# A change to a kernel

A Trainium2 kernel in Tile. Each change is traced through the code before it is run; then its result is given, and at the end why.

## The inputs

From the reference program:

~~~python
D_MODEL = 1024
BATCH = 1
SEQ = 256
DEPTH = 2
D_MIX = D_MODEL
HEAD_DIM = 64
M_WIDTH = D_MIX // 2
M_HEAD_DIM = 128
M_HEADS = M_WIDTH // M_HEAD_DIM
M_CHUNK = 64
CONV_W = 4
B_WIDTH = D_MIX // 4
B_HEADS = B_WIDTH // HEAD_DIM
MOBA_BLOCK = 256
MOBA_TOPK = 3
N_WIDTH = D_MIX // 4
N_HEADS = N_WIDTH // HEAD_DIM
CMP_LEN = 32
CMP_STRIDE = 16
CMP_HIDDEN = 128
SEL_BLOCK = 64
SEL_TOPK = 16
WINDOW = 512
Q_BLOCK = 64
D_FF = 4 * D_MODEL
ROPE_THETA = 500000.0
ROT_DIM = HEAD_DIM // 4
NORM_EPS = 1e-6
NEG = -1e30
BIG = 1e9
SPLITS = ((M_WIDTH,) * 4 + (M_HEADS, M_HEADS)
          + (B_WIDTH,) * 3
          + (N_WIDTH,) + (HEAD_DIM,) * 6
          + (3 * N_HEADS,))
D_IN = sum(SPLITS)
SPLIT_POINTS = tuple(int(v) for v in np.cumsum(SPLITS)[:-1])
GRID_W = 64
CTX_LEN = 256
N_MIXERS = 2
N_HEADS_2 = 8
N_KV_HEADS = 2
HEAD_DIM_2 = D_MODEL // N_HEADS_2
KV_REP = N_HEADS_2 // N_KV_HEADS
QKV_DIM = (N_HEADS_2 + 2 * N_KV_HEADS) * HEAD_DIM_2
Q_BLOCK_2 = 128
N_MOD = 6
def setup_inputs(seed=0):
    out = dict(first_inputs(seed))
    for name, value in second_inputs(seed + 1).items():
        if name != "x":
            out[name + "_2"] = value
    return out
def setup_inputs(seed=0):
    import zlib
    import numpy as np
    out = dict(_drawn_inputs(seed))
    spreads = {}
    factors = {'m_norm': 5.06,
     'moba_qk_norm': 8.0,
     'nsa_q_norm': 8.0,
     'nsa_k_norm': 8.0,
     'cmp_pe': 8.0,
     'norm_mix': 3.067,
     'ctx_2': 4.45,
     'norm1_gain_2': 8.0,
     'norm2_gain_2': 8.0,
     'q_norm_gain_2': 8.0,
     'k_norm_gain_2': 8.0,
     'attn_sinks_2': 8.0}
    for name, (base, spread) in spreads.items():
        noise = np.random.default_rng([zlib.crc32(name.encode()), seed]).standard_normal(out[name].shape)
        drawn = base * np.exp(spread * noise) if base else spread * noise
        out[name] = __import__('jax').numpy.asarray(drawn.astype(out[name].dtype))
    for name, factor in factors.items():
        out[name] = (out[name] * factor).astype(out[name].dtype)
    return out
~~~

## The kernel

This version passes the check below. Parts that the changes do not touch are left out, as marked.

~~~python
import math
from contextlib import ExitStack
import numpy as np
import concourse.bass as bass
import concourse.tile as tile
from concourse import mybir
from concourse._compat import with_exitstack
F32 = mybir.dt.float32
F32R = mybir.dt.float32r
U32 = mybir.dt.uint32
AF = mybir.ActivationFunctionType
ALU = mybir.AluOpType
AX = mybir.AxisListType
P = 128
S = 256
D = 1024
KC = 8
EPS = 1e-6
NEG = -1e30
NT = 16
class Side:
    def __init__(self, w, parts, pm, pt, t8, t2, sfx):
        self.w, self.parts, self.pm, self.pt, self.t8, self.t2, self.sfx = w, parts, pm, pt, t8, t2, sfx
class Net:
    def __init__(self, ctx, tc, io):
        self.tc, self.nc, self.io = tc, tc.nc, io
        self.cst = ctx.enter_context(tc.tile_pool(name="cst", bufs=1))
        self.sb = ctx.enter_context(tc.tile_pool(name="sb", bufs=1))
        self.ps = ctx.enter_context(tc.tile_pool(name="ps", bufs=1, space=bass.MemoryType.PSUM))
        self.dr = ctx.enter_context(tc.tile_pool(name="dr", bufs=1, space=bass.MemoryType.DRAM))
        self.bufs = {"w": 4, "ws": 4, "wb": 3, "b8": 5, "k8": 7, "k4": 4, "k2": 6, "b2": 2}
        self.pbufs = {"A": 2, "B": 2, "C": 4}
        self.uid = 0
        self.fg = Side("w", True, "C", "A", "k8", "k2", "f")
        self.bg = Side("wb", False, "B", "B", "b8", "b2", "b")
        self.consts()
    def t(self, tag, shape, dtype=F32, bufs=None):
        self.uid += 1
        return self.sb.tile(list(shape), dtype, tag=tag, name=f"{tag}_{self.uid}", bufs=bufs or self.bufs[tag])
    def p(self, tag, shape):
        self.uid += 1
        return self.ps.tile(list(shape), F32, tag=tag, name=f"ps{tag}_{self.uid}", bufs=self.pbufs[tag])
    def load(self, tag, shape, src, bufs=None):
        r = self.t(tag, shape, bufs=bufs)
        self.nc.sync.dma_start(r, src)
        return r
    def const(self, name, shape, src=None):
        r = self.cst.tile(list(shape), F32, tag=name, name="c_" + name)
        self.nc.sync.dma_start(r, self.io[name] if src is None else src)
        return r
    def consts(self):
        nc, io = self.nc, self.io
        self.ident = self.const("ident", [P, P])
        self.iota = self.const("iota", [P, P])
        self.mask_q = self.const("mask_q", [P, P])
        self.mask_k = self.const("mask_k", [P, P])
        self.mask_c = self.const("mask_c", [P, 2, 15])
        self.valid = self.const("valid", [P, 2])
        self.rope1 = self.const("rope1", [P, 2, 2, 8])
        self.rope2 = self.const("rope2", [P, 2, 2, P])
        self.neghalf = self.cst.tile([P, 16], F32, tag="neghalf", name="neghalf")
        nc.vector.memset(self.neghalf, -0.5)
        self.ones4 = self.cst.tile([4, S], F32, tag="ones4", name="ones4")
        nc.vector.memset(self.ones4, 1.0)
        self.cone = self.cst.tile([P, 1], F32, tag="cone", name="cone")
        nc.vector.memset(self.cone, 1.0)
    def rsqrt(self, ss, n, m, sfx):
        nc = self.nc
        cols = ss.shape[1]
        v = self.t("rsv" + sfx, [P, 16], bufs=2)
        r = self.t("rsr" + sfx, [P, 16], bufs=2)
        nc.vector.tensor_scalar(v[:m, :cols], ss, 1.0 / n, EPS, ALU.mult, ALU.add)
        nc.gpsimd.tensor_tensor(r[:m, :cols], v[:m, :cols], self.neghalf[:m, :cols], op=ALU.pow)
        return r[:m, :cols]
    def norm_T(self, sd, xt, scale, bias=None, dst=None):
        nc = self.nc
        ss = self.t("nss" + sd.sfx, [P, 2], bufs=2)
        xn = self.t(sd.t8, [P, 2, D])
        for b in range(2):
            nc.scalar.activation(xn[:, b], xt[:, b], AF.Square, accum_out=ss[:, b:b + 1])
        rs = self.rsqrt(ss, D, P, sd.sfx)
        for b in range(2):
            nc.vector.tensor_scalar(xn[:, b], xt[:, b], rs[:, b:b + 1], None, ALU.mult)
        if dst is None:
            tl = [self.t(sd.t8, [P, KC, S], F32R if sd.parts else F32) for _ in range(2 if sd.parts else 1)]
            dst = lambda k: (tl[0][:, k], tl[1][:, k] if sd.parts else None)
        for kp in range(KC // 2):
            pt = self.p(sd.pt, [P, 2, S])
            for j in range(2):
                for b in range(2):
                    nc.tensor.transpose(pt[:, j, b * P:(b + 1) * P], xn[:, b, (2 * kp + j) * P:(2 * kp + j + 1) * P], self.ident)
            for j in range(2):
                k = 2 * kp + j
                hi, lo = dst(k)
                sc = scale[:, k:k + 1]
                if bias is None:
                    nc.scalar.activation(hi, pt[:, j], AF.Copy, scale=sc)
                    nc.vector.scalar_tensor_tensor(lo, pt[:, j], sc, hi.bitcast(F32), ALU.mult, ALU.subtract)
                elif lo is None:
                    nc.scalar.activation(hi, pt[:, j], AF.Identity, bias=bias[:, k:k + 1], scale=sc)
                else:
                    y = self.t(sd.t2, [P, S])
                    nc.vector.tensor_scalar(y, pt[:, j], sc, bias[:, k:k + 1], ALU.mult, ALU.add)
                    self.split(hi, lo, y)
        def hT(k, b=None):
            return tuple(t if t is None or b is None else t[:, b * P:(b + 1) * P] for t in dst(k))
        return hT
    def split(self, hi, lo, src):
        self.nc.scalar.copy(hi, src)
        self.nc.vector.tensor_sub(lo, src, hi.bitcast(F32))
    def weights(self, sd, src, n=512):
        r = 1024 // n
        for i in range(src.shape[1] // r):
            raw = self.load(sd.w, [P, r, n], src[:, r * i:r * i + r, :])
            if not sd.parts:
                for j in range(r):
                    yield r * i + j, (raw[:, j], None)
                continue
            hi, lo = self.t("ws", [P, r, n], F32R), self.t("ws", [P, r, n], F32R)
            self.split(hi, lo, raw)
            for j in range(r):
                yield r * i + j, (hi[:, j], lo[:, j])
    def mac(self, out, a, b, first, last):
        (ah, al), (bh, bl) = a, b
        if bl is None:
            self.nc.tensor.matmul(out, ah, bh, start=first, stop=last)
            return
        self.nc.tensor.matmul(out, ah, bh, start=first, stop=False)
        self.nc.tensor.matmul(out, ah, bl, start=False, stop=False)
        self.nc.tensor.matmul(out, al, bh, start=False, stop=last)
    def tok(self, sd, src, hT, n=512, nk=KC):
        pk = [self.p(sd.pm, [P, n]) for _ in range(2)]
        for k, w in self.weights(sd, src, n):
            for b in range(2):
                self.mac(pk[b], hT(k, b), w, k == 0, k == nk - 1)
        return pk
    @staticmethod
    def cut(f, a, b):
        return tuple(None if t is None else t[:, a:b] for t in f)
    def block1(self, l, x):
        nc, io, sd = self.nc, self.io, self.fg
        cols = self.load("cols", [P, 2, KC], io["norm1"][l], bufs=2)
        hT = self.norm_T(sd, x, cols[:, 0])
# ... lines 144 to 155 left out
        cb = self.t("k2", [P, 32, 16])
# ... lines 157 to 192 left out
        nc.scalar.activation(em, em, AF.Exp, scale=-1.0)
# ... lines 194 to 265 left out
        sq = self.t("k4", [P, 2, 4, 128])
# ... lines 267 to 280 left out
        sq = self.t(sd.t8, [P, 2, 16, 64])
# ... lines 282 to 291 left out
        rt = self.t("k4", [P, 4, 2, 16, 8])
# ... lines 293 to 333 left out
        vc = self.t("vc", [16, 64], bufs=1)
# ... lines 335 to 347 left out
        def q_of(g, h):
            o = 64 * (h % 2)
            return (qkT[o:o + 64, h // 2] if g == 0 else qkT[o:o + 64, 4 + h // 2])
        def k_of(g, h):
            o = 64 * (h % 2)
            return qkT[o:o + 64, (2 + h // 2, 6, 7)[g]]
        sc = 64 ** -0.5
        PT = []
# ... lines 356 to 406 left out
        nc.scalar.activation(Pc, Pc, AF.Exp, scale=sc)
# ... lines 408 to 413 left out
        for h2 in range(2):
# ... lines 415 to 418 left out
            nc.vector.tensor_copy(PcT[0:15, 2 * h2:2 * h2 + 2], pt[0:15])
        def pv(o, v0, v1, pg, h, first, last):
            nc.tensor.matmul(o, v0, pg[:, h, 0:256], start=first, stop=False)
            nc.tensor.matmul(o[:, P:S], v1, pg[:, h, 256:384], start=False, stop=last)
        for kc in range(4):
            po = self.p(sd.pm, [P, S])
            for j in range(2):
                o = po[64 * j:64 * j + 64]
                if kc < 2:
                    h = 2 * kc + j
                    pv(o, bv[:, 0, h], bv[:, 1, h], PT[0], h, True, True)
                else:
                    h = 2 * (kc - 2) + j
                    nc.tensor.matmul(o, vc[0:15], PcT[0:15, h], start=True, stop=False)
                    pv(o, vsw[:, 0, 0], vsw[:, 1, 0], PT[1], h, False, False)
                    pv(o, vsw[:, 0, 1], vsw[:, 1, 1], PT[2], h, False, True)
            self.split(mh[:, 4 + kc], ml[:, 4 + kc], po)
        for n in range(2):
            pks = self.tok(sd, io["w_out"][l, n], lambda k, b: (mh[:, k, b * P:(b + 1) * P], ml[:, k, b * P:(b + 1) * P]))
            for b in range(2):
                xs = x[:, b, 512 * n:512 * n + 512]
                nc.vector.tensor_add(xs, xs, pks[b])
        hT = self.norm_T(sd, x, cols[:, 1])
        pk = [self.p(sd.pm, [P, 512]) for _ in range(4)]
        for c in range(8):
            uh, ul = self.t("k4", [P, 4, S], F32R), self.t("k4", [P, 4, S], F32R)
            for fp in range(2):
                pu = [self.p(sd.pt, [P, S]) for _ in range(2)]
                for k, w in self.weights(sd, io["w_ff1"][l, 2 * c + fp], 256):
                    for j in range(2):
                        self.mac(pu[j], self.cut(w, j * P, (j + 1) * P), hT(k), k == 0, k == KC - 1)
                for j in range(2):
                    f = 2 * fp + j
                    r = self.t("k2", [P, S])
                    nc.vector.tensor_scalar(r, pu[j], 0.0, None, ALU.max)
                    nc.scalar.activation(uh[:, f], r, AF.Square)
                    nc.gpsimd.tensor_mul(r, r, r)
                    nc.vector.tensor_sub(ul[:, f], r, uh[:, f].bitcast(F32))
            for n in range(2):
                for k, w in self.weights(sd, io["w_ff2"][l, c, n]):
                    for b in range(2):
                        o = slice(b * P, (b + 1) * P)
                        self.mac(pk[2 * n + b], (uh[:, k, o], ul[:, k, o]), w, c == 0 and k == 0, c == 7 and k == 3)
        for n in range(2):
            for b in range(2):
                xs = x[:, b, 512 * n:512 * n + 512]
                nc.vector.tensor_add(xs, xs, pk[2 * n + b])
    def ada(self, l):
        nc, io = self.nc, self.io
        last = l == 1
        cb = [self.load("kv", [P, D], io[n].partition_broadcast(P), bufs=2) for n in ("c", "c_ctx")]
        for t in cb:
            nc.scalar.activation(t, t, AF.Silu)
        mod = self.t("mod", [P, 2, 48], bufs=2)
        ab = self.load("adab", [P, 48], io["ada_b"][l], bufs=1)
        gn = self.load("gn", [P, 2, KC], io["norm2"][l], bufs=2)
        self.mod = mod
        for f in range(48):
            w = self.load("wb", [P, D], io["ada_w"][l, f])
            for s in range(2):
                if last and s == 1 and f >= 16:
                    continue
                junk = self.t("b2", [P, D], mybir.dt.bfloat16)
                nc.vector.scalar_tensor_tensor(junk, w, 1.0, cb[s], ALU.mult, ALU.mult, accum_out=mod[:, s, f:f + 1])
            yield
        for s in range(2):
            m = 16 if last and s == 1 else 48
            nc.vector.tensor_add(mod[:, s, 0:m], mod[:, s, 0:m], ab[:, 0:m])
            for j, g in ((8, 0), (32, 1)):
                if j < m:
                    nc.vector.scalar_tensor_tensor(mod[:, s, j:j + 8], mod[:, s, j:j + 8], 1.0, gn[:, g], ALU.add, ALU.mult)
    def gate(self, sd, col, n):
        nc = self.nc
        pg = self.p(sd.pt, [P, 4, P])
        for j in range(4):
            nc.tensor.matmul(pg[:, j], col[:, 4 * n + j:4 * n + j + 1].to_broadcast([P, P]), self.ident, start=True, stop=True)
        g = self.t(sd.t2, [P, 512])
        nc.scalar.copy(g, pg.rearrange("p j d -> p (j d)"))
        return g
    def qkv(self, sd, l, hT, rope, want_q=True):
        nc, io = self.nc, self.io
        h0 = 0 if want_q else 8
        nh = 10 - h0
        qs = [self.t(sd.t8, [P, nh, P]) for _ in range(2)]
        kv = self.t("kv", [P, 2, 2, S], bufs=2)
        kT, v = kv[:, 0], kv[:, 1].rearrange("p b (g d) -> p b g d", d=P)
        gq = self.load("qkg", [P, 2, P], io["qk_gain"][l].partition_broadcast(P), bufs=1)
        for n in range(0 if want_q else 2, 3):
            pks = self.tok(sd, io["w_qkv"][l, n], hT)
            for b in range(2):
                pk = pks[b].rearrange("p (a d) -> p a d", d=P)
                if n < 2:
                    nc.scalar.copy(qs[b][:, 4 * n:4 * n + 4], pk)
                else:
                    nc.scalar.copy(qs[b][:, 8 - h0:10 - h0], pk[:, 0:2])
                    nc.vector.tensor_copy(v[:, b], pk[:, 2:4])
        qT = self.t(sd.t8, [P, 8, S]) if want_q else None
        sq = self.t(sd.t8, [P, nh, P])
        for b in range(2):
            q = qs[b]
            nc.scalar.activation(sq, q, AF.Square)
            ss = self.t("qss" + sd.sfx, [P, 10], bufs=2)
            nc.vector.tensor_reduce(ss[:, 0:nh], sq, AX.X, ALU.add)
            rs = self.rsqrt(ss[:, 0:nh], P, P, sd.sfx)
            nc.vector.tensor_mul(q, q, rs[:, :, None].to_broadcast([P, nh, P]))
            if want_q:
                nc.vector.tensor_mul(q[:, 0:8], q[:, 0:8], gq[:, 0, None].to_broadcast([P, 8, P]))
            nc.vector.tensor_mul(q[:, nh - 2:nh], q[:, nh - 2:nh], gq[:, 1, None].to_broadcast([P, 2, P]))
            if rope:
                qv = q.rearrange("p n (a h f) -> p n a h f", a=2, h=2)
                tv = sq.rearrange("p n (a h f) -> p n a h f", a=2, h=2)
                sn = self.rope2[:, b, 1].rearrange("p (a h f) -> p a h f", a=2, h=2)
                for a in range(2):
                    for h in range(2):
                        nc.vector.tensor_mul(tv[:, :, a, h], qv[:, :, a, 1 - h], sn[:, a, h, None, :].rearrange("p x f -> p x f").to_broadcast([P, nh, 32]))
                nc.vector.tensor_mul(q, q, self.rope2[:, b, 0, None].to_broadcast([P, nh, P]))
                nc.vector.tensor_add(q, q, sq)
        for j in range(nh // 2):
            pt = self.p(sd.pt, [P, 2, S])
            for i in range(2):
                for b in range(2):
                    nc.tensor.transpose(pt[:, i, b * P:(b + 1) * P], qs[b][:, 2 * j + i], self.ident)
            dst = kT if j == nh // 2 - 1 else qT[:, 2 * j:2 * j + 2]
            if j % 2:
                nc.scalar.copy(dst, pt)
            else:
                nc.vector.tensor_copy(dst, pt)
        return qT, kT, v
    def attention(self, sd, qT, segs, sink=None, window=False):
        nc = self.nc
        sc = P ** -0.5
        ns = 2 * len(segs)
        nk = P * ns
        tl = [self.t(sd.t8, [P, 8, S], F32R if sd.parts else F32) for _ in range(2 if sd.parts else 1)]
        for h in range(8):
            g = h // 4
            PT = self.t("k4" if sd.parts else sd.t2, [P, ns, 2, P])
            for b in range(2):
                pS = self.p(sd.pm, [P, nk])
                for i, (kT, _) in enumerate(segs):
                    nc.tensor.matmul(pS[:, i * S:(i + 1) * S], qT[:, h, b * P:(b + 1) * P], kT[:, g], start=True, stop=True)
                if window:
                    o = S + (1 - b) * P
                    nc.vector.tensor_add(pS[:, o:o + P], pS[:, o:o + P], (self.mask_q, self.mask_k)[b])
                mx = self.t("amx" + sd.sfx, [P, 1], bufs=3)
                sm = self.t("asm" + sd.sfx, [P, 2], bufs=3)
                nc.vector.tensor_reduce(mx, pS, AX.X, ALU.max)
                if sink is None:
                    nc.vector.tensor_scalar(mx, mx, -sc, None, ALU.mult)
                else:
                    nc.vector.tensor_scalar(mx, mx, sc, sink[:, h:h + 1], ALU.mult, ALU.max)
                    nc.vector.tensor_scalar(mx, mx, -1.0, None, ALU.mult)
                Pm = self.t(sd.t2, [P, nk])
                nc.scalar.activation(Pm, pS, AF.Exp, bias=mx, scale=sc, accum_out=sm[:, 0:1])
                if sink is not None:
                    nc.scalar.activation(sm[:, 1:2], sink[:, h:h + 1], AF.Exp, bias=mx)
                    nc.vector.tensor_add(sm[:, 0:1], sm[:, 0:1], sm[:, 1:2])
                nc.vector.reciprocal(sm[:, 0:1], sm[:, 0:1])
                nc.vector.tensor_scalar(Pm, Pm, sm[:, 0:1], None, ALU.mult)
                pt = self.p(sd.pt, [P, ns, P])
                for i in range(ns):
                    nc.tensor.transpose(pt[:, i], Pm[:, i * P:(i + 1) * P], self.ident)
                if b:
                    nc.scalar.copy(PT[:, :, b], pt)
                else:
                    nc.vector.tensor_copy(PT[:, :, b], pt)
            po = self.p(sd.pm, [P, S])
            for i in range(ns):
                nc.tensor.matmul(po, segs[i // 2][1][:, i % 2, g], PT[:, i].rearrange("p b t -> p (b t)"), start=i == 0, stop=i == ns - 1)
            if sd.parts:
                self.split(tl[0][:, h], tl[1][:, h], po)
            else:
                nc.scalar.copy(tl[0][:, h], po)
        return lambda k, b: tuple(None if t is None else t[:, k, b * P:(b + 1) * P] for t in (tl + [None])[:2])
    def attn_out(self, sd, l, oT, gcol, xt):
        nc = self.nc
        for n in range(2):
            g = self.gate(sd, gcol, n)
            pks = self.tok(sd, self.io["w_o"][l, n], oT)
            for b in range(2):
                t = self.t(sd.t2, [P, 512])
                nc.vector.tensor_mul(t, pks[b], g)
                xs = xt[:, b, 512 * n:512 * n + 512]
                nc.vector.tensor_add(xs, xs, t)
    def top16(self, v, iu, src, tmp):
        nc = self.nc
        nc.vector.max(out=v[:, 0:8], in_=src)
        nc.vector.max_index(out=iu[:, 0:8], in_max=v[:, 0:8], in_values=src)
        nc.vector.match_replace(out=tmp, in_to_replace=v[:, 0:8], in_values=src, imm_value=-3e38)
        nc.vector.max(out=v[:, 8:16], in_=tmp)
        nc.vector.max_index(out=iu[:, 8:16], in_max=v[:, 8:16], in_values=tmp)
    def route(self, sd, l, hT):
        nc, io = self.nc, self.io
        sk = self.load("sk", [P, 2, P], io["sub_keys"][l], bufs=1)
        qT = [self.t(sd.t8, [P, 8, S]) for _ in range(2)]
        for n in range(8):
            po = [self.p(sd.pm, [P, S]) for _ in range(2)]
            for k, w in self.weights(sd, io["w_q"][l, n], 256):
                for f in range(2):
                    self.mac(po[f], self.cut(w, f * P, (f + 1) * P), hT(k), k == 0, k == KC - 1)
            for f in range(2):
                nc.scalar.copy(qT[n // 4][:, 2 * (n % 4) + f], po[f])
        ss = []
        for b in range(2):
            s = self.t(sd.t8, [P, 16, P])
            for q in range(4):
                pS = self.p(sd.pm, [P, 4, P])
                for j in range(4):
                    hh = 4 * q + j
                    nc.tensor.matmul(pS[:, j], qT[hh // 8][:, hh % 8, b * P:(b + 1) * P], sk[:, hh % 2], start=True, stop=True)
                nc.scalar.copy(s[:, 4 * q:4 * q + 4], pS)
            ss.append(s)
        out = []
        for s in ss:
            room = self.t(sd.t8, [P, 2048])
            def cut(a, n, k, dtype=F32):
                r = room[:, a:a + n]
                return (r if dtype is F32 else r.bitcast(dtype)).rearrange("p (h k) -> p h k", k=k)
            v, iu, fi = cut(0, 256, 16), cut(256, 256, 16, U32), cut(512, 256, 16)
            ts, pu = cut(768, 128, 16), cut(896, 128, 16, U32)
            pi, pf = cut(1024, 128, 16, U32), cut(1152, 128, 16)
            sel = room[:, 1280:1664].rearrange("p (c h k) -> p c h k", c=3, k=16)
            gz = room[:, 1664:1672]
            for hh in range(16):
                tmp = self.t(sd.t2, [P, P])
                self.top16(v[:, hh], iu[:, hh], s[:, hh], tmp)
            nc.vector.tensor_copy(fi, iu)
            cand = self.t(sd.t8, [P, 8, 16, 16])
            for h in range(8):
                nc.vector.tensor_tensor(cand[:, h], v[:, 2 * h, :, None].to_broadcast([P, 16, 16]),
                                        v[:, 2 * h + 1, None, :].to_broadcast([P, 16, 16]), op=ALU.add)
            for h in range(8):
                tmp = self.t(sd.t2, [P, S])
                self.top16(ts[:, h], pu[:, h], cand[:, h].rearrange("p a b -> p (a b)"), tmp)
            eq = self.t(sd.t8, [P, 8, 16, 16])
            for half in range(2):
                if half == 0:
                    nc.vector.tensor_scalar(pi, pu, 4, None, ALU.logical_shift_right)
                else:
                    nc.vector.tensor_scalar(pi, pu, 15, None, ALU.bitwise_and)
                nc.vector.tensor_copy(pf, pi)
                for h in range(8):
                    nc.vector.tensor_tensor(eq[:, h], pf[:, h, :, None].to_broadcast([P, 16, 16]),
                                            self.iota[:, None, 0:16].to_broadcast([P, 16, 16]), op=ALU.is_equal)
                    nc.vector.tensor_mul(eq[:, h], eq[:, h], fi[:, 2 * h + half, None, :].to_broadcast([P, 16, 16]))
                nc.vector.tensor_reduce(sel[:, half], eq, AX.X, ALU.add)
            gs = sel[:, 2]
            nc.vector.tensor_sub(gs, ts, ts[:, :, 0:1].to_broadcast([P, 8, 16]))
            nc.scalar.activation(gs, gs, AF.Exp)
            nc.vector.tensor_reduce(gz, gs, AX.X, ALU.add)
            nc.vector.reciprocal(gz, gz)
            nc.vector.tensor_mul(gs, gs, gz[:, :, None].to_broadcast([P, 8, 16]))
            pt = self.p(sd.pt, [P, 3, P])
            for j in range(3):
                nc.tensor.transpose(pt[:, j], sel[:, j].rearrange("p h k -> p (h k)"), self.ident)
            R = self.t("R", [P, 3, P], bufs=2)
            nc.scalar.copy(R, pt)
            out.append(R)
        return out
    def spread(self, sd, R, Gd, nb0):
        nc = self.nc
        for b, r in enumerate(R):
            for q in range(P // NT):
                st = self.t(sd.t8, [P, P, NT])
                for m in range(NT // 4):
                    pG = self.p(sd.pm, [P, 4, P])
                    for j in range(4):
                        n = q * NT + 4 * m + j
                        if j % 2 == 0:
                            E2 = self.t(sd.t2, [P, 2, 2, P])
                        E = E2[:, j % 2]
                        nc.vector.tensor_scalar(E[:, 0], self.iota, r[:, 0, n:n + 1], None, ALU.is_equal)
                        nc.vector.tensor_scalar(E[:, 1], self.iota, r[:, 1, n:n + 1], r[:, 2, n:n + 1], ALU.is_equal, ALU.mult)
                        nc.tensor.matmul(pG[:, j], E[:, 0], E[:, 1], start=True, stop=True)
                    nc.scalar.copy(st[:, :, 4 * m:4 * m + 4], pG.rearrange("p n e -> p e n"))
                nc.sync.dma_start(Gd[:, nb0 + b * (P // NT) + q], st)
    def experts(self, l, hs, N, Gd, side):
        nc, io = self.nc, self.io
        nb = N // NT
        wide = N == 512
        if wide:
            acc = [self.t("k8", [P, 2, D]) for _ in range(2)]
        else:
            pv = [self.p("C", [P, 512]) for _ in range(4)]
        for c in range(32):
            G = self.t("k8" if c % 2 else "b8", [P, nb, 4, NT])
            nc.sync.dma_start(G, Gd[:, :, 4 * c:4 * c + 4])
            for tp in range(2):
                W, V = [], []
                for j in range(2):
                    t4 = 2 * tp + j
                    e = 4 * c + t4
                    if t4 % 2 == 0 and side is not None:
                        next(side, None)
                    raw = self.load("w", [P, KC, P], io["u"][l, e])
                    uh, ul = self.t("ws", [P, KC, P], F32R), self.t("ws", [P, KC, P], F32R)
                    self.split(uh, ul, raw)
                    raw = self.load("wb", [P, D], io["v"][l, e])
                    vs = self.t("k8", [P, 2, D], F32R)
                    self.split(vs[:, 0], vs[:, 1], raw)
                    pA = self.p("A", [P, N])
                    for k in range(KC):
                        self.mac(pA, (uh[:, k], ul[:, k]), hs(k), k == 0, k == KC - 1)
                    ge = self.t("k2", [P, N])
                    nc.scalar.activation(ge, pA, AF.Gelu_apprx_tanh)
                    g3 = ge.rearrange("p (n t) -> p n t", t=NT)
                    nc.vector.tensor_mul(g3, g3, G[:, :, t4])
                    ws = self.t("k4", [P, 2, N], F32R)
                    self.split(ws[:, 0], ws[:, 1], ge)
                    W.append(ws)
                    V.append(vs)
                for b in range(N // P):
                    for d in range(2):
                        po = self.p("C", [P, 512]) if wide else pv[2 * b + d]
                        for j in range(2):
                            self.mac(po, tuple(W[j][:, i, b * P:(b + 1) * P] for i in range(2)),
                                     tuple(V[j][:, i, 512 * d:512 * d + 512] for i in range(2)),
                                     j == 0 and (wide or c + tp == 0), j == 1 and (wide or c * 2 + tp == 63))
                        if wide:
                            a = acc[b // 2][:, b % 2, 512 * d:512 * d + 512]
                            if c + tp == 0:
                                nc.vector.tensor_copy(a, po)
                            else:
                                nc.vector.tensor_add(a, a, po)
        if side is not None:
            for _ in side:
                pass
        for d in range(2):
            for b in range(N // P):
                yield b, d, acc[b // 2][:, b % 2, 512 * d:512 * d + 512] if wide else pv[2 * b + d]
    def add_gated(self, sd, xt, b, d, y, g):
        nc = self.nc
        t = self.t("k2", [P, 512])
        nc.vector.tensor_mul(t, y, g)
        xs = xt[:, b, 512 * d:512 * d + 512]
        nc.vector.tensor_add(xs, xs, t)
    def block2(self, x):
        nc, io, fg, bg = self.nc, self.io, self.fg, self.bg
        Gd = [self.dr.tile([P, n, P, NT], F32, tag=f"G{n}", name=f"G{n}") for n in (32, 16)]
        xcd = self.dr.tile([P, 2, D], F32, tag="xcd", name="xcd")
        def col(mod, s, j):
            return mod[:, s, 8 * j:8 * j + 8]
        for _ in self.ada(0):
            pass
        mod = self.mod
        xc = self.t("b8", [P, 2, D])
        nc.sync.dma_start(xc, io["ctx"].rearrange("(b p) d -> p b d", p=P))
        hT = self.norm_T(bg, xc, col(mod, 1, 1), col(mod, 1, 0))
        qT, kTc, vc = self.qkv(bg, 0, hT, False)
        oT = self.attention(bg, qT, [(kTc, vc)])
        self.attn_out(bg, 0, oT, col(mod, 1, 2), xc)
        hc = self.norm_T(bg, xc, col(mod, 1, 4), col(mod, 1, 3))
        nc.sync.dma_start(xcd, xc)
        self.spread(bg, self.route(bg, 0, hc), Gd[0], 16)
        hT = self.norm_T(fg, x, col(mod, 0, 1), col(mod, 0, 0))
        qT, kT, v = self.qkv(fg, 0, hT, True)
        oT = self.attention(fg, qT, [(kTc, vc), (kT, v)])
        self.attn_out(fg, 0, oT, col(mod, 0, 2), x)
        hs = [self.t("b8", [P, 4, 512], F32R) for _ in range(4)]
        def hs0(k):
            return hs[k // 4][:, k % 4], hs[2 + k // 4][:, k % 4]
        hT = self.norm_T(fg, x, col(mod, 0, 4), col(mod, 0, 3), lambda k: tuple(t[:, 0:S] for t in hs0(k)))
        for k in range(KC):
            self.split(*(t[:, S:512] for t in hs0(k)), hc(k)[0])
        self.spread(fg, self.route(fg, 0, hT), Gd[0], 0)
        ada = self.ada(1)
        y = list(self.experts(0, hs0, 512, Gd[0], ada))
        mod1 = self.mod
        xc = self.t("b8", [P, 2, D])
        nc.sync.dma_start(xc, xcd)
        gates = {}
        for b, d, a in y:
            if b % 2 == 0:
                gates[b] = self.gate(fg, col(mod, b // 2, 5), d)
            self.add_gated(fg, (x, xc)[b // 2], b % 2, d, a, gates[b - b % 2])
        mod = mod1
        hT = self.norm_T(fg, x, col(mod, 0, 1), col(mod, 0, 0))
        hc = self.norm_T(bg, xc, col(mod, 1, 1), col(mod, 1, 0))
        qT, kT, v = self.qkv(fg, 1, hT, True)
        _, kTc, vc = self.qkv(bg, 1, hc, False, False)
        sink = self.load("sink", [P, 8], io["sinks"].partition_broadcast(P), bufs=1)
        oT = self.attention(fg, qT, [(kTc, vc), (kT, v)], sink, True)
        self.attn_out(fg, 1, oT, col(mod, 0, 2), x)
        hs1 = [self.t("b8", [P, KC, S], F32R) for _ in range(2)]
        hT = self.norm_T(fg, x, col(mod, 0, 4), col(mod, 0, 3), lambda k: (hs1[0][:, k], hs1[1][:, k]))
        self.spread(fg, self.route(fg, 1, hT), Gd[1], 0)
        for b, d, a in self.experts(1, lambda k: (hs1[0][:, k], hs1[1][:, k]), S, Gd[1], None):
            if b == 0:
                g = self.gate(fg, col(mod, 0, 5), d)
            self.add_gated(fg, x, b, d, a, g)
def _rows(w):
    s = w.shape
    return np.ascontiguousarray(np.moveaxis(w.reshape(s[:-2] + (s[-2] // P, P, s[-1])), -3, -2))
def _tiles(w, c=512):
    s = w.shape
    n = s[-1] // c
    r = w.reshape(s[:-2] + (s[-2] // P, P, n, c))
    r = np.moveaxis(r, -2, -4)
    return np.ascontiguousarray(np.moveaxis(r, -3, -2))
def _cols(v):
    s = v.shape
    return np.ascontiguousarray(np.moveaxis(v.reshape(s[:-1] + (s[-1] // P, P)), -2, -1))
def layout(i):
    f = np.float32
# ... lines 823 to 831 left out
    slots = [mg[:, 0]] * 4 + [mg[:, 1]] * 4 + [nq] * 4 + [nk[:, 1]] * 2 + [nk[:, 2]] * 2
# ... lines 833 to 841 left out
    a["c"] = i["c_2"].reshape(D)
    a["c_ctx"] = i["c_ctx_2"]
    a["ctx"] = i["ctx_2"][0]
    a["ada_w"] = np.ascontiguousarray(i["ada_w_2"].transpose(0, 2, 1)).reshape(2, 48, P, D)
    a["ada_b"] = np.ascontiguousarray(i["ada_b_2"].reshape(2, 48, P).transpose(0, 2, 1))
    a["norm2"] = np.ascontiguousarray(np.stack([_cols(i["norm1_gain_2"]), _cols(i["norm2_gain_2"])], 2))
    a["w_qkv"] = _tiles(i["w_qkv_2"])
    a["qk_gain"] = np.ascontiguousarray(np.stack([i["q_norm_gain_2"], i["k_norm_gain_2"]], 1))
# ... lines 850 to 852 left out
    a["sub_keys"] = np.ascontiguousarray(i["peer_sub_keys_2"].transpose(0, 3, 1, 2))
    a["u"] = np.ascontiguousarray(i["peer_u_2"].reshape(2, P, P, KC, P).transpose(0, 2, 4, 3, 1))
    a["v"] = np.ascontiguousarray(i["peer_v_2"].reshape(2, P, P, D).transpose(0, 2, 1, 3))
    r = np.arange(P)
    a["ident"] = np.eye(P, dtype=f)
    a["iota"] = np.broadcast_to(r.astype(f), (P, P)).copy()
    a["mask_q"] = np.where(r[None, :] <= r[:, None], 0.0, NEG).astype(f)
    a["mask_k"] = np.ascontiguousarray(a["mask_q"].T)
# ... lines 861 to 864 left out
    ang = t.astype(f)[:, :, None] * inv.astype(f)
    half = 64
    inv2 = (f(10000.0) ** (-np.arange(0, half, 2, dtype=f) / f(half))).astype(f)
    ax = np.stack([t // 64, t % 64], -1).astype(f)
    ang2 = ax[..., None] * inv2
    co, si = np.cos(ang2).astype(f), np.sin(ang2).astype(f)
    a["rope2"] = np.ascontiguousarray(np.stack([np.stack([co, co], 3), np.stack([-si, si], 3)], 2).reshape(P, 2, 2, P))
    a["rope1"] = np.ascontiguousarray(np.stack([np.cos(ang), np.sin(ang)], 2).astype(f))
    return a
@with_exitstack
def tile_two_blocks(ctx: ExitStack, tc: tile.TileContext, io: dict, out: bass.AP):
    net = Net(ctx, tc, io)
    x = net.cst.tile([P, 2, D], F32, tag="x", name="x")
    tc.nc.sync.dma_start(x, io["x"].rearrange("(b p) d -> p b d", p=P))
    for l in range(2):
        net.block1(l, x)
    net.block2(x)
    tc.nc.sync.dma_start(out[0].rearrange("(b p) d -> p b d", p=P), x)
def kernel(**inputs):
    import concourse.bacc as bacc
    from concourse.bass_utils import run_bass_kernel_spmd
    nc = bacc.Bacc("TRN2", target_bir_lowering=False, num_devices=1)
    inputs = {n: np.asarray(v) for n, v in inputs.items()}
    arrays, io = {}, {}
    for name, v in dict(layout(inputs), x=inputs["x"][0]).items():
        v = np.ascontiguousarray(v)
        arrays[f"in_{name}"] = v
        io[name] = nc.dram_tensor(f"in_{name}", v.shape, mybir.dt.from_np(v.dtype), kind="ExternalInput").ap()
    out = nc.dram_tensor("out_0_dram", (1, S, D), F32, kind="ExternalOutput").ap()
    with tile.TileContext(nc) as tc:
        tile_two_blocks(tc, io, out)
    r = run_bass_kernel_spmd(nc, [arrays], core_ids=[0])
    return r.results[0]["out_0_dram"]
~~~

## The check

Each version is built for the chip and then run in the instruction-level simulator with its race detector on. The run must end, and the outputs must be finite and agree with the reference within bounds. A version can fail by a data race, a semaphore race, a deadlock, NaN or inf, wrong values, a read of memory that it has not written, or a refusal by the build. The simulator fills memory that was never written with NaN and refuses most reads of bytes that still belong to an earlier tile. Tile gives a tile its slot at its first write; tiles of one tag take their slots in the order in which the code first writes them, while other ready work may be reordered; a deadlock over slots is found when the kernel is built.

## Change 1, to the kernel above

~~~diff
--- before.py
+++ after.py
@@ -33,6 +33,7 @@
         self.uid = 0
         self.fg = Side("w", True, "C", "A", "k8", "k2", "f")
         self.bg = Side("wb", False, "B", "B", "b8", "b2", "b")
+        self.rt = Side("w", True, "B", "B", "k8", "b2", "f")
         self.consts()
     def t(self, tag, shape, dtype=F32, bufs=None):
         self.uid += 1
@@ -470,8 +471,8 @@
         for t in cb:
             nc.scalar.activation(t, t, AF.Silu)
         mod = self.t("mod", [P, 2, 48], bufs=2)
-        ab = self.load("adab", [P, 48], io["ada_b"][l], bufs=1)
-        gn = self.load("gn", [P, 2, KC], io["norm2"][l], bufs=2)
+        self.adab = self.load("adab", [P, 48], io["ada_b"][l], bufs=2)
+        self.gn = self.load("gn", [P, 2, KC], io["norm2"][l], bufs=2)
         self.mod = mod
         for f in range(48):
             w = self.load("wb", [P, D], io["ada_w"][l, f])
@@ -481,12 +482,13 @@
                 junk = self.t("b2", [P, D], mybir.dt.bfloat16)
                 nc.vector.scalar_tensor_tensor(junk, w, 1.0, cb[s], ALU.mult, ALU.mult, accum_out=mod[:, s, f:f + 1])
             yield
-        for s in range(2):
-            m = 16 if last and s == 1 else 48
-            nc.vector.tensor_add(mod[:, s, 0:m], mod[:, s, 0:m], ab[:, 0:m])
-            for j, g in ((8, 0), (32, 1)):
-                if j < m:
-                    nc.vector.scalar_tensor_tensor(mod[:, s, j:j + 8], mod[:, s, j:j + 8], 1.0, gn[:, g], ALU.add, ALU.mult)
+    def modulation(self, l, part):
+        nc, mod = self.nc, self.mod
+        lo, hi, j, g = ((0, 16, 8, 0), (16, 48, 32, 1))[part]
+        ns = 1 if l == 1 and part == 1 else 2
+        for s in range(ns):
+            nc.vector.tensor_add(mod[:, s, lo:hi], mod[:, s, lo:hi], self.adab[:, lo:hi])
+            nc.vector.scalar_tensor_tensor(mod[:, s, j:j + 8], mod[:, s, j:j + 8], 1.0, self.gn[:, g], ALU.add, ALU.mult)
     def gate(self, sd, col, n):
         nc = self.nc
         pg = self.p(sd.pt, [P, 4, P])
@@ -639,28 +641,40 @@
             pi, pf = cut(1024, 128, 16, U32), cut(1152, 128, 16)
             sel = room[:, 1280:1664].rearrange("p (c h k) -> p c h k", c=3, k=16)
             gz = room[:, 1664:1672]
+            ra, rb = cut(1672, 128, 16), cut(1800, 128, 16)
             for hh in range(16):
                 tmp = self.t(sd.t2, [P, P])
                 self.top16(v[:, hh], iu[:, hh], s[:, hh], tmp)
             nc.vector.tensor_copy(fi, iu)
-            cand = self.t(sd.t8, [P, 8, 16, 16])
+            cand = self.t(sd.t8, [P, 8, 112])
+            v4 = v.rearrange("p (h c) k -> p h c k", c=2)
+            for lo, n, a0, m in ((0, 4, 0, 16), (64, 12, 4, 4)):
+                nc.vector.tensor_tensor(cand[:, :, lo:lo + n * m].rearrange("p h (a b) -> p h a b", b=m),
+                                        v4[:, :, 0, a0:a0 + n, None].to_broadcast([P, 8, n, m]),
+                                        v4[:, :, 1, None, 0:m].to_broadcast([P, 8, n, m]), op=ALU.add)
             for h in range(8):
-                nc.vector.tensor_tensor(cand[:, h], v[:, 2 * h, :, None].to_broadcast([P, 16, 16]),
-                                        v[:, 2 * h + 1, None, :].to_broadcast([P, 16, 16]), op=ALU.add)
-            for h in range(8):
-                tmp = self.t(sd.t2, [P, S])
-                self.top16(ts[:, h], pu[:, h], cand[:, h].rearrange("p a b -> p (a b)"), tmp)
+                tmp = self.t(sd.t2, [P, 112])
+                self.top16(ts[:, h], pu[:, h], cand[:, h], tmp)
+            far = pf
+            nc.vector.tensor_copy(far, pu)
+            nc.vector.tensor_scalar(far, far, 63.5, None, ALU.is_gt)
             eq = self.t(sd.t8, [P, 8, 16, 16])
             for half in range(2):
+                for r, (sh, mask) in ((ra, (4, 15)), (rb, (2, 3))):
+                    if half == 0:
+                        nc.vector.tensor_scalar(pi, pu, sh, None, ALU.logical_shift_right)
+                    else:
+                        nc.vector.tensor_scalar(pi, pu, mask, None, ALU.bitwise_and)
+                    nc.vector.tensor_copy(r, pi)
                 if half == 0:
-                    nc.vector.tensor_scalar(pi, pu, 4, None, ALU.logical_shift_right)
-                else:
-                    nc.vector.tensor_scalar(pi, pu, 15, None, ALU.bitwise_and)
-                nc.vector.tensor_copy(pf, pi)
-                for h in range(8):
-                    nc.vector.tensor_tensor(eq[:, h], pf[:, h, :, None].to_broadcast([P, 16, 16]),
-                                            self.iota[:, None, 0:16].to_broadcast([P, 16, 16]), op=ALU.is_equal)
-                    nc.vector.tensor_mul(eq[:, h], eq[:, h], fi[:, 2 * h + half, None, :].to_broadcast([P, 16, 16]))
+                    nc.vector.tensor_scalar(rb, rb, -12.0, None, ALU.add)
+                nc.vector.tensor_sub(rb, rb, ra)
+                nc.vector.tensor_mul(rb, rb, far)
+                nc.vector.tensor_add(ra, ra, rb)
+                nc.vector.tensor_tensor(eq, ra[:, :, :, None].to_broadcast([P, 8, 16, 16]),
+                                        self.iota[:, None, None, 0:16].to_broadcast([P, 8, 16, 16]), op=ALU.is_equal)
+                f4 = fi.rearrange("p (h c) k -> p h c k", c=2)
+                nc.vector.tensor_mul(eq, eq, f4[:, :, half, None, :].to_broadcast([P, 8, 16, 16]))
                 nc.vector.tensor_reduce(sel[:, half], eq, AX.X, ALU.add)
             gs = sel[:, 2]
             nc.vector.tensor_sub(gs, ts, ts[:, :, 0:1].to_broadcast([P, 8, 16]))
@@ -682,17 +696,33 @@
                 st = self.t(sd.t8, [P, P, NT])
                 for m in range(NT // 4):
                     pG = self.p(sd.pm, [P, 4, P])
+                    n = q * NT + 4 * m
+                    E1, E2 = self.t(sd.t2, [P, 4, P]), self.t(sd.t2, [P, 4, P])
+                    for E, i in ((E1, 0), (E2, 1)):
+                        nc.vector.tensor_tensor(E, self.iota[:, None].to_broadcast([P, 4, P]),
+                                                r[:, i, n:n + 4, None].to_broadcast([P, 4, P]), op=ALU.is_equal)
                     for j in range(4):
-                        n = q * NT + 4 * m + j
-                        if j % 2 == 0:
-                            E2 = self.t(sd.t2, [P, 2, 2, P])
-                        E = E2[:, j % 2]
-                        nc.vector.tensor_scalar(E[:, 0], self.iota, r[:, 0, n:n + 1], None, ALU.is_equal)
-                        nc.vector.tensor_scalar(E[:, 1], self.iota, r[:, 1, n:n + 1], r[:, 2, n:n + 1], ALU.is_equal, ALU.mult)
-                        nc.tensor.matmul(pG[:, j], E[:, 0], E[:, 1], start=True, stop=True)
+                        nc.scalar.activation(E2[:, j], E2[:, j], AF.Copy, scale=r[:, 2, n + j:n + j + 1])
+                        nc.tensor.matmul(pG[:, j], E1[:, j], E2[:, j], start=True, stop=True)
                     nc.scalar.copy(st[:, :, 4 * m:4 * m + 4], pG.rearrange("p n e -> p e n"))
                 nc.sync.dma_start(Gd[:, nb0 + b * (P // NT) + q], st)
-    def experts(self, l, hs, N, Gd, side):
+    def hidden(self, l, e, hs, N):
+        nc, io = self.nc, self.io
+        raw = self.load("w", [P, KC, P], io["u"][l, e])
+        uh, ul = self.t("ws", [P, KC, P], F32R), self.t("ws", [P, KC, P], F32R)
+        self.split(uh, ul, raw)
+        pA = self.p("A", [P, N])
+        for k in range(KC):
+            self.mac(pA, (uh[:, k], ul[:, k]), hs(k), k == 0, k == KC - 1)
+        ge = self.t("k2", [P, N])
+        nc.scalar.activation(ge, pA, AF.Gelu_apprx_tanh)
+        return ge
+    def ahead(self, l, hs, N, n):
+        kept = self.dr.tile([n, P, N], F32, tag=f"kept{l}", name=f"kept{l}")
+        for e in range(n):
+            self.nc.sync.dma_start(kept[e], self.hidden(l, e, hs, N))
+        return kept
+    def experts(self, l, hs, N, Gd, kept, side):
         nc, io = self.nc, self.io
         nb = N // NT
         wide = N == 512
@@ -710,17 +740,13 @@
                     e = 4 * c + t4
                     if t4 % 2 == 0 and side is not None:
                         next(side, None)
-                    raw = self.load("w", [P, KC, P], io["u"][l, e])
-                    uh, ul = self.t("ws", [P, KC, P], F32R), self.t("ws", [P, KC, P], F32R)
-                    self.split(uh, ul, raw)
+                    if e < kept.shape[0]:
+                        ge = self.load("k2", [P, N], kept[e])
+                    else:
+                        ge = self.hidden(l, e, hs, N)
                     raw = self.load("wb", [P, D], io["v"][l, e])
                     vs = self.t("k8", [P, 2, D], F32R)
                     self.split(vs[:, 0], vs[:, 1], raw)
-                    pA = self.p("A", [P, N])
-                    for k in range(KC):
-                        self.mac(pA, (uh[:, k], ul[:, k]), hs(k), k == 0, k == KC - 1)
-                    ge = self.t("k2", [P, N])
-                    nc.scalar.activation(ge, pA, AF.Gelu_apprx_tanh)
                     g3 = ge.rearrange("p (n t) -> p n t", t=NT)
                     nc.vector.tensor_mul(g3, g3, G[:, :, t4])
                     ws = self.t("k4", [P, 2, N], F32R)
@@ -752,24 +778,34 @@
         nc.vector.tensor_mul(t, y, g)
         xs = xt[:, b, 512 * d:512 * d + 512]
         nc.vector.tensor_add(xs, xs, t)
-    def block2(self, x):
-        nc, io, fg, bg = self.nc, self.io, self.fg, self.bg
-        Gd = [self.dr.tile([P, n, P, NT], F32, tag=f"G{n}", name=f"G{n}") for n in (32, 16)]
-        xcd = self.dr.tile([P, 2, D], F32, tag="xcd", name="xcd")
-        def col(mod, s, j):
-            return mod[:, s, 8 * j:8 * j + 8]
-        for _ in self.ada(0):
-            pass
-        mod = self.mod
+    @staticmethod
+    def col(mod, s, j):
+        return mod[:, s, 8 * j:8 * j + 8]
+    def context(self):
+        nc, io, bg, col = self.nc, self.io, self.bg, self.col
+        ada = self.ada(0)
+        for _ in range(16):
+            next(ada)
+        mod = self.mod0 = self.mod
+        self.modulation(0, 0)
         xc = self.t("b8", [P, 2, D])
         nc.sync.dma_start(xc, io["ctx"].rearrange("(b p) d -> p b d", p=P))
         hT = self.norm_T(bg, xc, col(mod, 1, 1), col(mod, 1, 0))
-        qT, kTc, vc = self.qkv(bg, 0, hT, False)
-        oT = self.attention(bg, qT, [(kTc, vc)])
+        qT, self.kTc, self.vc = self.qkv(bg, 0, hT, False)
+        oT = self.attention(bg, qT, [(self.kTc, self.vc)])
+        for _ in ada:
+            pass
+        self.modulation(0, 1)
         self.attn_out(bg, 0, oT, col(mod, 1, 2), xc)
-        hc = self.norm_T(bg, xc, col(mod, 1, 4), col(mod, 1, 3))
-        nc.sync.dma_start(xcd, xc)
-        self.spread(bg, self.route(bg, 0, hc), Gd[0], 16)
+        self.hc = self.norm_T(bg, xc, col(mod, 1, 4), col(mod, 1, 3))
+        self.xcd = self.dr.tile([P, 2, D], F32, tag="xcd", name="xcd")
+        nc.sync.dma_start(self.xcd, xc)
+        self.Rc = self.route(bg, 0, self.hc)
+    def block2(self, x):
+        nc, io, fg, bg, rt, col = self.nc, self.io, self.fg, self.bg, self.rt, self.col
+        Gd = [self.dr.tile([P, n, P, NT], F32, tag=f"G{n}", name=f"G{n}") for n in (32, 16)]
+        mod, hc, kTc, vc, xcd = self.mod0, self.hc, self.kTc, self.vc, self.xcd
+        self.spread(bg, self.Rc, Gd[0], 16)
         hT = self.norm_T(fg, x, col(mod, 0, 1), col(mod, 0, 0))
         qT, kT, v = self.qkv(fg, 0, hT, True)
         oT = self.attention(fg, qT, [(kTc, vc), (kT, v)])
@@ -780,10 +816,13 @@
         hT = self.norm_T(fg, x, col(mod, 0, 4), col(mod, 0, 3), lambda k: tuple(t[:, 0:S] for t in hs0(k)))
         for k in range(KC):
             self.split(*(t[:, S:512] for t in hs0(k)), hc(k)[0])
-        self.spread(fg, self.route(fg, 0, hT), Gd[0], 0)
+        self.spread(rt, self.route(rt, 0, hT), Gd[0], 0)
+        kept = self.ahead(0, hs0, 512, 40)
         ada = self.ada(1)
-        y = list(self.experts(0, hs0, 512, Gd[0], ada))
+        y = list(self.experts(0, hs0, 512, Gd[0], kept, ada))
         mod1 = self.mod
+        self.modulation(1, 0)
+        self.modulation(1, 1)
         xc = self.t("b8", [P, 2, D])
         nc.sync.dma_start(xc, xcd)
         gates = {}
@@ -801,8 +840,10 @@
         self.attn_out(fg, 1, oT, col(mod, 0, 2), x)
         hs1 = [self.t("b8", [P, KC, S], F32R) for _ in range(2)]
         hT = self.norm_T(fg, x, col(mod, 0, 4), col(mod, 0, 3), lambda k: (hs1[0][:, k], hs1[1][:, k]))
-        self.spread(fg, self.route(fg, 1, hT), Gd[1], 0)
-        for b, d, a in self.experts(1, lambda k: (hs1[0][:, k], hs1[1][:, k]), S, Gd[1], None):
+        self.spread(rt, self.route(rt, 1, hT), Gd[1], 0)
+        h1 = lambda k: (hs1[0][:, k], hs1[1][:, k])
+        kept = self.ahead(1, h1, S, 64)
+        for b, d, a in self.experts(1, h1, S, Gd[1], kept, None):
             if b == 0:
                 g = self.gate(fg, col(mod, 0, 5), d)
             self.add_gated(fg, x, b, d, a, g)
@@ -876,6 +917,7 @@
     net = Net(ctx, tc, io)
     x = net.cst.tile([P, 2, D], F32, tag="x", name="x")
     tc.nc.sync.dma_start(x, io["x"].rearrange("(b p) d -> p b d", p=P))
+    net.context()
     for l in range(2):
         net.block1(l, x)
     net.block2(x)
~~~

### Trace

1. The diff, in order.
 - `Net.__init__`: new side `rt` (weights "w", PSUM "B"/"B", SBUF "k8"/"b2", suffix "f").
 - `ada`: `ab` and `gn` become `self.adab` (bufs 1 to 2) and `self.gn`. The tail moves out to `modulation(l, part)` over columns 0:16 or 16:48.
 - `route`: `ra`, `rb` inside `room`; `cand` becomes [P, 8, 112]; index decoding uses `far`; `eq` is built in whole-tile instructions.
 - `spread`: E1/E2 of [P, 4, P] in `sd.t2`, with the weight applied by a scalar-engine Copy.
 - `hidden`, `ahead`: the first expert product, kept in DRAM tiles `kept0` [40, P, 512] and `kept1` [64, P, 256].
 - `experts`: takes `kept` and loads "k2" from it, or calls `hidden`.
 - `context`: the former first part of `block2`, now before `block1`, with `ada(0)` cut in two: 16 steps, then norm, qkv and attention, then the other 32 steps. Tags include "kv", "wb", "b2", "b8".
 - `block2`: uses `self.mod0`, `self.hc`, `self.Rc`, and `rt` for routing; `modulation(1, ...)` after the experts.
 - `tile_two_blocks`: calls `net.context()`.

2. Space. `adab` grows by one slot of 48*4 = 192 bytes per partition; `rt` reuses existing tags. `kept` lies in DRAM. Growth is small.

3. `route` arithmetic. In `room`, `gz` ends at 1672, `ra` spans 1672:1800 and `rb` 1800:1928, below 2048. Does the candidate cut keep every top-16 pair? A pair (a, b) of sorted lists has (a+1)(b+1) pairs at least as large, so it needs (a+1)(b+1) <= 16. Rows 0 to 3 keep all 16 columns: 64 entries. Row 4 needs b+1 <= 3, and 4 columns are kept: 12*4 = 48 entries, total 112, all written by the two `tensor_tensor` trips.
 Decode: position 64 gives 64>>2 = 16, minus 12 is 4, and 64&3 = 0. Position 111 gives 27-12 = 15 and 3. Position 63 is near (63 > 63.5 is false): 3 and 15. `ra + far*(rb-ra)` selects properly, and `rb` is rewritten for half 1 without the -12. Values are small, so fp32 is exact. `far` occupies `pf`, which nothing else writes now. The arithmetic holds.

4. `spread`. The first trip q=0, m=0 has n = 0; the last has q=7, m=3, n = 7*16+12 = 124, so columns 124:128 of `r`. `E1[:, j]` is iota == index; E2 likewise, then scaled per partition by `r[:, 2, n+j]`. The former code multiplied in the same instruction, with the same result. A per-partition `scale` on `AF.Copy` appears in `norm_T` as `scale=sc`. E1 and E2 occupy both "b2" slots, and both are released by matmuls that depend on nothing later of that tag. Clean.

5. `modulation`. Part 0 covers columns 0:16 with gain columns 8:16; part 1 covers 16:48 with 32:40. For l=1, part 1, `ns` = 1, matching the skipped columns. In `context`, part 0 is traced after f = 0..15 and needs only those. `attn_out` reads columns 16:24, after `modulation(0, 1)`. Every column is written before its read.

6. The split of `ada(0)`, by slots. Are the "kv" slots free when `qkv` needs one? `cb = [self.load("kv", [P, D], ..., bufs=2) for n in ("c", "c_ctx")]` takes both "kv" slots: `cb[0]` and `cb[1]`. The next allocation of that tag is `kv = self.t("kv", [P, 2, 2, S], bufs=2)` in `qkv(bg, 0, hT, False)`, first written at n = 2 by `nc.vector.tensor_copy(v[:, b], pk[:, 2:4])`. It needs the slot of `cb[0]` (or `cb[1]`).

7. When is `cb[0]` released? After its last reader. The reader is `nc.vector.scalar_tensor_tensor(junk, w, 1.0, cb[s], ...)`, for f = 0 to 47 (l = 0, nothing is skipped). `for _ in range(16): next(ada)` traces f = 0..15: the first `next` runs through f = 0 to its yield, the sixteenth ends at f = 15. Trips f = 16..47 are traced only at `for _ in ada: pass`, after `attention`. So both `cb` tiles keep readers until f = 47, and in code order `kv` asks for a slot before those readers.

8. Could the scheduler run f = 16..47 ahead of `qkv`'s copy into `kv`, since their data do not depend on it? Each trip needs `w = self.load("wb", ...)` and `junk = self.t("b2", [P, D], bfloat16)`, and tiles of one tag are first written in code order.
 - "wb" has 3 slots. `bg.w` is "wb", so `qkv`'s weight tiles for n = 0, 1, 2 come first. They are read by matmuls into "B" PSUM tiles. These can drain up to n = 2, since the output pairs of n = 0 and 1 are copied away into `qs`, and the n = 2 matmuls do not need `kv`. Thus "wb" alone need not block.
 - "b2" has 2 slots and `bg.t2` is "b2". `attention(bg, ...)` allocates `PT = self.t(... sd.t2 ...)` and `Pm = self.t(sd.t2, [P, nk])` for each of 8 heads, all first written before `junk` of f = 16.

9. Does the first write of those attention tiles need `kv`? `Pm` is written by `nc.scalar.activation(Pm, pS, AF.Exp, ...)`; `pS` by the matmul of `qT` with `kT[:, g]`; and `kT` is `kv[:, 0]`, written from `pt` in the same `kv` tile. So `Pm` needs `kv` to hold a slot.
 The loop: `kv` waits for release of `cb`; the release waits for the f = 47 multiply; that waits for `junk` of f = 16, which comes after every `PT` and `Pm` in "b2"; those wait for `kT`, hence for `kv`. The cycle closes, and no alternative engine order opens it.

10. Was this cycle present earlier? The former `for _ in self.ada(0): pass` traced all 48 trips before `qkv`, so the last readers of `cb` preceded `kv`. In the new second use, `ada(1)` within `experts`, `cb` waits for the layer-0 `kv` tiles, whose readers are all traced already, and `qkv(fg, 1, ...)` follows the whole of `ada(1)`. Only the split in `context` is affected.

11. Remaining places. `Rc` holds both "R" slots through `block1`, and `spread(bg, self.Rc, ...)` is traced before the next `route`, so they free. `hc` holds a "b8" slot through `block1`; parts of `block1` are left out, so its "b8" use is not judged. `kept[e]` is written for e = 0..39 (0..63 in layer 1) and read under `e < kept.shape[0]`, so every read has its write. `hidden` keeps one "w" tile, one "A" tile, two "ws" and a "k2"; nothing holds these across trips. Lines of `layout` are left out, but the diff does not touch them.

12. Weighing. Route arithmetic, spread, modulation and kept buffers showed no fault. The "kv" slot cycle is certain on every schedule, and slot cycles are found as the kernel is built, before any value is computed. The forecast is a deadlock: `kv` of the context `qkv` can never take a slot, because both are held by `cb` until trips that stand behind attention's "b2" tiles.

Verdict before the run: it deadlocks (chance of passing: 3 in 100).

### Result

The version deadlocked.

~~~text
DeadlockException: Deadlock detected!
Tile sk_1987_10082 (needed by I-10083, InstDMACopy from kernel.py::46) is waiting for a slot of tag 'sk' of pool 'sb' (bufs=1); all of that tag's slots are held by sk_321_965.
Tile kv_66_244 (needed by I-330, InstTensorCopy from kernel.py::516) is waiting for a slot of tag 'kv' of pool 'sb' (bufs=2); all of that tag's slots are held by kv_1_90, kv_2_92.
Tile wb_205_668 (needed by I-669, InstDMACopy from kernel.py::46) is waiting for a slot of tag 'wb' of pool 'sb' (bufs=3); all of that tag's slots are held by wb_196_650, wb_199_656, wb_202_662.
Tile psB_94_355 (needed by I-356, InstMatmult from kernel.py::542) is waiting for a slot of tag 'B' of pool 'ps' (bufs=2); all of that tag's slots are held by psB_80_303, psB_81_304.
Tile ws_1942_9873 (needed by I-9875, InstTensorCopy from kernel.py::110) is waiting for a slot of tag 'ws' of pool 'sb' (bufs=4); all of that tag's slots are held by ws_1936_9837, ws_1937_9838, ws_1939_9855, ws_1940_9856.
Tile w_1959_9958 (needed by I-9959, InstDMACopy from kernel.py::46) is waiting for a slot of tag 'w' of pool 'sb' (bufs=4); all of that tag's slots are held by w_1941_9871, w_1944_9889, w_1953_9922, w_1956_9940.
Tile qkg_4163_22303 (needed by I-22304, InstDMACopy from kernel.py::46) is waiting for a slot of tag 'qkg' of pool 'sb' (bufs=1); all of that tag's slots are held by qkg_4104_22004.
If the tiles on a line above must be live at the same time, raise bufs= for their tag or give some of them another tag.
  line 936, in kernel: with tile.TileContext(nc) as tc:
~~~

## Trying a fix

Steps 6 to 9 found it: `kv_66_244`, for the copy at line 516, waits on `kv_1_90` and `kv_2_92`, the two `cb` tiles. The repair here keeps layer 0's `cb` out of "kv"; "k4", unused by `context`, has slots of at least 4096 bytes and costs no space.

~~~diff
--- before.py
+++ after.py
@@ -468,5 +468,6 @@
         nc, io = self.nc, self.io
         last = l == 1
-        cb = [self.load("kv", [P, D], io[n].partition_broadcast(P), bufs=2) for n in ("c", "c_ctx")]
+        tag, bufs = ("kv", 2) if last else ("k4", 4)
+        cb = [self.load(tag, [P, D], io[n].partition_broadcast(P), bufs=bufs) for n in ("c", "c_ctx")]
         for t in cb:
             nc.scalar.activation(t, t, AF.Silu)
~~~

The context `kv` finds a free slot, so attention, the "b2" tiles and trips f = 16 to 47 can proceed and release `cb`. `block1` may wait for "k4", but nothing in `context` waits for `block1`. Slot totals do not grow. The risk is a hidden second fault: `hc`, one `kv` and both "R" tiles stay live through `block1`, whose left-out lines likely avoid those tags. That risk is modest. Chance of passing: 86 in 100.

The patched version passed the check.

The run confirms that the cycle is gone and that values hold; the patched version was not run on a chip. The patch cures the fault for the check and keeps the split. It gives up some room for overlap: `cb` holds two of four "k4" slots until f = 47. The forecast's view of `block1` was partly a guess at left-out lines.

## Why change 1 failed

The case turns on two rules of Tile, which the check states in part: tiles of one tag are first written in code order, and a slot is freed only after its tile's last use, which for the `cb` tiles is their last read.

On a chip. The build stops while the instructions are being ordered, so no program exists and nothing reaches a chip.

The trace in hindsight. The forecast was right, by the right cause; steps 6 to 9 decided it. Recounted: 192 bytes for `adab`, 64 + 48 = 112 candidates, `rb` ending at 1928, 16 trips before `qkv` and 32 after.

Step 9 omits a nearer block: PSUM "B" is full behind the same copy, and the cycle through "b2" still stands. Step 11 left "b8" in `block1` open because lines are left out. The patched version keeps `context` before `block1`, with `hc` held through it, and the changes to route, spread and kept buffers, which settles that doubt for the check.

To carry over. When a generator that holds tiles is suspended part-way, list the tags it still holds and the slots left in each. If code before its resumption needs more slots than are left, its remaining trips must be free to run ahead of that code: neither data nor a shared tag may put them behind it. When tiles move to another tag, count that tag's live tiles at its fullest point.
